# A change to a kernel

A Trainium2 kernel in Tile. Each change is traced through the code before it is run; then its result is given, and at the end why.

## The inputs

From the reference program:

~~~python
D_MODEL = 2048
BATCH = 1
SEQ = 256
DEPTH = 2
N_MIXERS = 2
ATT_GROUPS = ((128, 1), (512, 4), (2048, 16))
N_GROUPS = len(ATT_GROUPS)
HEAD_DIM = 128
HEADS_PER_GROUP = D_MODEL // HEAD_DIM
ATT_WIDTH = HEADS_PER_GROUP * HEAD_DIM
A_IN_COLS = 3 * N_GROUPS * ATT_WIDTH + ATT_WIDTH
BLOCK = 128
N_BUCKETS = 32
MAX_DISTANCE = 2048
CONV_WIDTH = 31
CONV_CH = D_MODEL
B_IN_COLS = 3 * CONV_CH
EPS = 1e-6
N_A = (DEPTH + 1) // 2
N_B = DEPTH // 2
kernel_name = "hybrid_dilated_attn_conformer_conv"
_drawn_inputs = setup_inputs
def setup_inputs(seed: int = 0) -> dict:
    key = jax.random.key(seed)
    ks = jax.random.split(key, 16)
    f32 = jnp.float32
    nrm = lambda k, shape, scale: jax.random.normal(k, shape, f32) * scale
    return {
        "x": nrm(ks[0], (BATCH, SEQ, D_MODEL), 1.0),
        "norm_g": 1.0 + nrm(ks[1], (DEPTH, D_MODEL), 0.02),
        "rel_bias": nrm(ks[2], (N_BUCKETS, N_GROUPS * HEADS_PER_GROUP), 0.3),
        "a_w_in": nrm(ks[3], (N_A, D_MODEL, A_IN_COLS), D_MODEL ** -0.5),
        "a_q_gain": 1.0 + nrm(ks[4], (N_A, N_GROUPS, HEAD_DIM), 0.02),
        "a_k_gain": 1.0 + nrm(ks[5], (N_A, N_GROUPS, HEAD_DIM), 0.02),
        "a_w_out": nrm(ks[6], (N_A, ATT_WIDTH, D_MODEL), ATT_WIDTH ** -0.5),
        "b_w_in": nrm(ks[7], (N_B, D_MODEL, B_IN_COLS), D_MODEL ** -0.5),
        "b_b_in": nrm(ks[8], (N_B, B_IN_COLS), 0.02),
        "b_conv_w": nrm(ks[9], (N_B, CONV_WIDTH, CONV_CH), CONV_WIDTH ** -0.5),
        "b_conv_b": nrm(ks[10], (N_B, CONV_CH), 0.02),
        "b_ln_g": 1.0 + nrm(ks[11], (N_B, CONV_CH), 0.02),
        "b_ln_b": nrm(ks[12], (N_B, CONV_CH), 0.02),
        "b_w_out": nrm(ks[13], (N_B, CONV_CH, D_MODEL), CONV_CH ** -0.5),
        "b_b_out": nrm(ks[14], (N_B, D_MODEL), 0.02),
    }
def setup_inputs(seed=0):
    import zlib
    import numpy as np
    out = dict(_drawn_inputs(seed))
    spreads = {}
    factors = {'norm_g': 4.993,
     'a_q_gain': 8.0,
     'a_k_gain': 8.0,
     'b_b_in': 5.621,
     'b_conv_b': 11.226,
     'b_ln_g': 28.649,
     'b_ln_b': 28.76,
     'b_b_out': 23.864}
    for name, (base, spread) in spreads.items():
        noise = np.random.default_rng([zlib.crc32(name.encode()), seed]).standard_normal(out[name].shape)
        drawn = base * np.exp(spread * noise) if base else spread * noise
        out[name] = __import__('jax').numpy.asarray(drawn.astype(out[name].dtype))
    for name, factor in factors.items():
        out[name] = (out[name] * factor).astype(out[name].dtype)
    return out
~~~

## The kernel

This version passes the check below.

~~~python
import math
from contextlib import ExitStack
import numpy as np
import concourse.bass as bass
import concourse.tile as tile
from concourse import mybir
from concourse.masks import make_identity
from concourse._compat import with_exitstack
F32 = mybir.dt.float32
F32R = mybir.dt.float32r
AF = mybir.ActivationFunctionType
ALU = mybir.AluOpType
AX = mybir.AxisListType
P = 128
D = 2048
S = 256
KT = D // P
NH = 16
NG = 3
DILATION = (1, 4, 16)
WINDOW = (128, 512, 2048)
NSET = 8
CG = 5
TAPS = 31
EPS = 1e-6
NEG = -1.0e30
N_BUCKETS = 32
MAX_DISTANCE = 2048
V_G0, V_G1, V_QG, V_KG, V_BIN = 0, 16, 32, 35, 38
V_CB, V_LG, V_LB, V_BO, V_CW = 86, 102, 118, 134, 150
V_N = V_CW + KT * TAPS
V_HEAD = V_BIN
@with_exitstack
def hybrid_kernel(ctx: ExitStack, tc: tile.TileContext, x_perm, x_tok, x_nat, vecs, rel, onehot, maskrow,
                  w_in, w_out, v_in, v_out, b_out, out):
    nc = tc.nc
    cpool = ctx.enter_context(tc.tile_pool(name="cpool", bufs=1))
    wpool = ctx.enter_context(tc.tile_pool(name="wpool", bufs=5))
    bpool = ctx.enter_context(tc.tile_pool(name="bpool", bufs=1))
    dram = ctx.enter_context(tc.tile_pool(name="dram", bufs=1, space=bass.MemoryType.DRAM))
    psum = ctx.enter_context(tc.tile_pool(name="psum", bufs=1, space=bass.MemoryType.PSUM))
    ctx.enter_context(tc.manual_schedule())
    def bank(tag, name, bufs):
        return psum.tile([P, 512], F32, tag=tag, name=name, bufs=bufs)
    turns = {"acc": 0, "t": 0}
    ring = [0, 1, 2, 3]
    def acc_tile(name):
        turns["acc"] += 1
        return bank(f"acc{ring[turns['acc'] % len(ring)]}", name, 1)
    def t_tile(name, i=None):
        if i is None:
            turns["t"] += 1
            i = turns["t"] % 2
        return bank(f"t{i}", name, 1)
    N_A = NSET * CG * 8
    N_WO = N_A + 2 * KT
    N_VI = N_WO + 6 * KT
    N_ALL = N_VI + 2 * KT
    LEAD = 3
    steps = {}
    def at(n, fn, *args):
        steps.setdefault(n, []).append((fn, args))
    NGLU = 8
    NB = 12
    def source(n):
        if n < N_A:
            return w_in[n]
        if n < N_WO:
            return w_out[n - N_A]
        if n < N_VI:
            return v_in[n - N_WO]
        return v_out[n - N_VI]
    def low_engine(n):
        if n < N_WO + 12:
            return nc.gpsimd if N_A + 3 <= n < N_A + 16 else nc.vector
        if n < N_VI - 3:
            return nc.gpsimd
        return nc.vector if n % 3 == 1 else nc.gpsimd
    staged = {}
    def new_chunk(n):
        raw = wpool.tile([P, 1024], F32, tag="raw", name=f"raw{n}")
        hi = wpool.tile([P, 1024], F32R, tag="hi", name=f"hi{n}")
        lo = wpool.tile([P, 1024], F32R, tag="lo", name=f"lo{n}")
        staged[n] = hi, lo
        return raw, hi, lo
    def stage(n):
        raw, hi, lo = new_chunk(n)
        if n < 8:
            xr = load_x(n)
        nc.sync.dma_start(raw, source(n))
        if n < LEAD:
            split_halves(n, raw, hi, lo, xr)
            return
        nc.scalar.copy(hi, raw)
        if n < 8:
            split_x(n, xr)
        low_engine(n).tensor_tensor(lo, raw, hi.bitcast(F32), op=ALU.subtract)
    def split_halves(n, raw, hi, lo, xr):
        for i in range(2):
            sl = slice(i * 512, (i + 1) * 512)
            nc.scalar.copy(hi[:, sl], raw[:, sl])
            x_split(2 * n + i, xr[:, i, :])
            nc.vector.tensor_tensor(lo[:, sl], raw[:, sl], hi[:, sl].bitcast(F32), op=ALU.subtract)
    vec = cpool.tile([P, V_N], F32, name="vec")
    ident = cpool.tile([P, P], F32, name="ident")
    ones = cpool.tile([P, 1], F32, name="ones")
    nhalf = cpool.tile([P, 4], F32, name="nhalf")
    nc.gpsimd.memset(ones, 1.0)
    nc.gpsimd.memset(nhalf, -0.5)
    def rsqrt_mean(dst, src, count, n):
        nc.gpsimd.tensor_scalar(dst, src, 1.0 / count, EPS, op0=ALU.mult, op1=ALU.add)
        nc.gpsimd.tensor_tensor(dst, dst, nhalf[:, :n], op=ALU.pow)
    xh = bpool.tile([P, KT, S], F32R, tag="xh", name="xh")
    xl = bpool.tile([P, KT, S], F32R, tag="xl", name="xl")
    mixed = {}
    def open_mixed():
        mixed["h"] = bpool.tile([P, NH, S], F32R, tag="yh", name="yh")
        mixed["l"] = bpool.tile([P, NH, S], F32R, tag="yl", name="yl")
    ph1 = ExitStack()
    apool = ph1.enter_context(tc.tile_pool(name="apool", bufs=1))
    r0 = cpool.tile([P, 2], F32, name="r0")
    r0h = cpool.tile([P, 2], F32, name="r0h")
    gqk = cpool.tile([P, NG], F32, name="gqk")
    ssx = cpool.tile([P, 2, 2], F32, name="ssx")
    def x_split(k, xr):
        g0 = vec[:, V_G0 + k:V_G0 + k + 1]
        if k == 0:
            nc.vector.tensor_scalar(xh[:, k, :], xr, g0, None, op0=ALU.mult)
        else:
            nc.scalar.activation(xh[:, k, :], xr, AF.Copy, scale=g0)
        nc.vector.scalar_tensor_tensor(xl[:, k, :], xr, g0, xh[:, k, :].bitcast(F32), op0=ALU.mult, op1=ALU.subtract)
    def load_first():
        xr = apool.tile([P, 2, S], F32, tag="sc", name="xr0", bufs=2)
        nc.gpsimd.dma_start(vec[:, :V_HEAD], vecs[:, :V_HEAD])
        raw, hi, lo = new_chunk(0)
        for i in range(2):
            sl = slice(i * 512, (i + 1) * 512)
            nc.sync.dma_start(raw[:, sl], source(0)[:, sl])
            nc.scalar.dma_start(xr[:, i:i + 1], x_perm[:, i:i + 1, :])
        warm_up()
        split_halves(0, raw, hi, lo, xr)
    def load_x(c):
        xr = apool.tile([P, 2, S], F32, tag=("sc", "pr")[c % 2], name=f"xr{c}", bufs=2)
        nc.sync.dma_start(xr, x_perm[:, c * 2:(c + 1) * 2, :])
        return xr
    def split_x(c, xr):
        for i in range(2):
            x_split(c * 2 + i, xr[:, i, :])
    def load_tokens(i):
        if i == 0:
            mixed["x"] = bpool.tile([P, 4, D // 2], F32, tag="yh", name="x_tok")
        nc.sync.dma_start(mixed["x"][:, i, :], x_tok[i])
    def token_squares(i):
        xt = mixed["x"][:, i, :]
        nc.scalar.activation(xt, xt, AF.Square, accum_out=ssx[:, i % 2, i // 2:i // 2 + 1])
    def warm_up():
        ps = t_tile("ps_warm")
        for i in range(20):
            nc.tensor.transpose(ps[:, (i % 4) * P:(i % 4 + 1) * P], ident, ident)
        e = cpool.tile([P, 4], F32, name="e_warm")
        nc.scalar.activation(e, nhalf, AF.Exp)
    def token_sums(ps, c0, src):
        for b in range(2):
            nc.tensor.matmul(ps[:, c0 + b:c0 + b + 1], lhsT=src[:, b * P:(b + 1) * P], rhs=ones, start=True, stop=True)
    for i in range(4):
        at(4 + i, load_tokens, i)
        at(7 + i, token_squares, i)
    def first_norm():
        mixed.clear()
        st = cpool.tile([P, 2], F32, name="st_r0")
        nc.vector.tensor_tensor(st, ssx[:, :, 0], ssx[:, :, 1], op=ALU.add)
        rsqrt_mean(r0, st, D, 2)
        nc.gpsimd.tensor_scalar(r0h, r0, 0.5, 0.0, op0=ALU.mult, op1=ALU.add)
        nc.vector.scalar_tensor_tensor(gqk, vec[:, V_QG:V_QG + NG], P ** -0.5, vec[:, V_KG:V_KG + NG],
                                       op0=ALU.mult, op1=ALU.mult)
        nc.sync.dma_start(vec[:, V_HEAD:], vecs[:, V_HEAD:])
    btab = dram.tile([NH, 4096], F32, name="btab")
    brow = {}
    def bias_load(part):
        if part == 0:
            brow["rb"] = apool.tile([N_BUCKETS, NG * NH], F32, name="rb")
            nc.sync.dma_start(brow["rb"], rel)
            brow["oh"] = bpool.tile([N_BUCKETS, 4096], F32, tag="yl", name="oh")
            nc.sync.dma_start(brow["oh"], onehot)
        else:
            brow["row"] = bpool.tile([NH, 4096], F32, tag="yh", name="row")
            nc.sync.dma_start(brow["row"], bass.AP(tensor=maskrow.tensor, offset=maskrow.offset, ap=[[0, NH], [1, 4096]]))
    def bias_split(f):
        if f == 0:
            brow["hi"] = apool.tile([N_BUCKETS, NG * NH], F32R, name="rb_hi")
            brow["lo"] = apool.tile([N_BUCKETS, NG * NH], F32R, name="rb_lo")
            nc.scalar.copy(brow["hi"], brow["rb"])
            nc.vector.tensor_tensor(brow["lo"], brow["rb"], brow["hi"].bitcast(F32), op=ALU.subtract)
        brow["oh_r"] = apool.tile([N_BUCKETS, 1024], F32R, tag="pp", name=f"oh_r{f}", bufs=1)
        nc.scalar.copy(brow["oh_r"], brow["oh"][:, f * 1024:(f + 1) * 1024])
    def bias_rows(f, half):
        ps = t_tile(f"ps_b{f}_{half}")
        for g, c0, c1 in (((0, 0, 512),), ((1, 0, 256), (2, 256, 512)))[half]:
            for i, part in enumerate(("hi", "lo")):
                nc.tensor.matmul(ps[:NH, c0:c1], lhsT=brow[part][:, g * NH:(g + 1) * NH],
                                 rhs=brow["oh_r"][:, half * 512 + c0:half * 512 + c1], start=i == 0, stop=i == 1)
        row = brow["row"][:, f * 1024 + half * 512:f * 1024 + (half + 1) * 512]
        nc.vector.tensor_tensor(row, ps[:NH, :], row, op=ALU.add)
    def bias_store(f):
        sl = slice(f * 1024, (f + 1) * 1024)
        nc.scalar.dma_start(btab[:, sl], brow["row"][:, sl])
    for i in range(2):
        at(11 + i, bias_load, i)
    for f, e in enumerate((17, 21, 23, 25)):
        at(e - 1, bias_split, f)
        at(e, bias_rows, f, 0)
        at(e + 1, bias_rows, f, 1)
        at(e + 2, bias_store, f)
    biases = {}
    def load_bias(head):
        bt = apool.tile([P, 2, 512], F32, tag="bt", name=f"bt{head}", bufs=2)
        base = btab[:, :]
        for f in range(4):
            src = bass.AP(tensor=base.tensor, offset=base.offset + head * 4096 + f * 1024,
                          ap=[[1, 64], [128, 8], [1, 64]])
            p0 = (f % 2) * 64
            nc.sync.dma_start(bt[p0:p0 + 64, f // 2, :].rearrange("p (s i) -> p s i", s=8), src)
        biases[head] = bt
    acc_a = {}
    def project(n):
        hi, lo = staged.pop(n)
        cg, kc = divmod(n, 8)
        if kc == 0:
            acc_a[cg] = [acc_tile(f"acc{cg}_{b}") for b in range(2)]
        acc = acc_a[cg]
        order = [(b, p) for b in range(2) for p in range(3)]
        if n < 8:
            order.sort(key=lambda x: x[1])
        for i in range(2):
            k = kc * 2 + i
            wh, wl = hi[:, i * 512:(i + 1) * 512], lo[:, i * 512:(i + 1) * 512]
            for b, p in order:
                sl = slice(b * P, (b + 1) * P)
                nc.tensor.matmul(acc[b], lhsT=(xl if p == 1 else xh)[:, k, sl], rhs=wl if p == 2 else wh,
                                 start=k == 0 and p == 0, stop=k == KT - 1 and p == 2)
    class Set:
        pass
    sets = [Set() for _ in range(NSET)]
    for hs in range(NSET):
        sets[hs].qk, sets[hs].qn, sets[hs].rq, sets[hs].pq, sets[hs].pp = {}, {}, {}, {}, {}
        sets[hs].pz, sets[hs].gz = {}, {}
        sets[hs].hs = hs
    def qk_sums(hs, g):
        acc = acc_a[hs * CG + g]
        for b in range(2):
            n = f"{hs}_{g}_{b}"
            sq = apool.tile([P, 4, P], F32, tag="sq", name=f"sq{n}", bufs=2)
            nc.scalar.activation(sq, acc[b].rearrange("p (c d) -> p c d", c=4), AF.Square, scale=r0[:, b:b + 1])
            ss = apool.tile([P, 4], F32, tag="ss", name=f"ss{n}", bufs=2)
            nc.vector.tensor_reduce(ss, sq, op=ALU.add, axis=AX.X)
            rq = apool.tile([P, 4], F32, tag="rq", name=f"rq{n}", bufs=2)
            rsqrt_mean(rq, ss, P, 4)
            nc.gpsimd.tensor_scalar(rq, rq, r0[:, b:b + 1], 0.0, op0=ALU.mult, op1=ALU.add)
            sets[hs].rq[g, b] = rq
    def qk_norm(hs, g):
        acc = acc_a.pop(hs * CG + g)
        for b in range(2):
            qn = apool.tile([P, 4, P], F32, tag="qn", name=f"qn{hs}_{g}_{b}", bufs=2)
            nc.vector.tensor_tensor(qn, acc[b].rearrange("p (c d) -> p c d", c=4),
                                    sets[hs].rq[g, b][:, :, None].to_broadcast([P, 4, P]), op=ALU.mult)
            sets[hs].qn[g, b] = qn
    def qk_turn(hs, g, b):
        ps = t_tile(f"psq{hs}_{g}_{b}").rearrange("p (c d) -> p c d", c=4)
        qn = sets[hs].qn.pop((g, b))
        for c in range(4):
            nc.tensor.transpose(ps[:, c, :], qn[:, c, :], ident)
        sets[hs].pq[g, b] = ps
    def qk_split(hs, g, b):
        if b == 0:
            sets[hs].qk[g] = apool.tile([P, 4, 2, S], F32R, tag="qk", name=f"qk{hs}_{g}", bufs=3)
        qk = sets[hs].qk[g]
        ps = sets[hs].pq.pop((g, b))
        sl = slice(b * P, (b + 1) * P)
        qh, ql, kh, kl = qk[:, 0:2, 0, sl], qk[:, 0:2, 1, sl], qk[:, 2:4, 0, sl], qk[:, 2:4, 1, sl]
        nc.scalar.copy(qh, ps[:, 0:2])
        nc.scalar.activation(kh, ps[:, 2:4], AF.Copy, scale=gqk[:, g:g + 1])
        nc.vector.tensor_tensor(ql, ps[:, 0:2], qh.bitcast(F32), op=ALU.subtract)
        nc.vector.scalar_tensor_tensor(kl, ps[:, 2:4], gqk[:, g:g + 1], kh.bitcast(F32), op0=ALU.mult, op1=ALU.subtract)
    def v_split(hs, part, width):
        acc = acc_a[hs * CG + 3 + part]
        out_ = []
        for b in range(2):
            vh = apool.tile([P, width], F32R, tag=f"vh{part}", name=f"vh{hs}_{part}_{b}", bufs=2)
            vl = apool.tile([P, width], F32R, tag=f"vl{part}", name=f"vl{hs}_{part}_{b}", bufs=2)
            nc.scalar.activation(vh, acc[b][:, :width], AF.Copy, scale=r0[:, b:b + 1])
            nc.vector.scalar_tensor_tensor(vl, acc[b][:, :width], r0[:, b:b + 1], vh.bitcast(F32),
                                           op0=ALU.mult, op1=ALU.subtract)
            out_.append((vh, vl))
        if part == 0:
            sets[hs].v01 = out_
        else:
            sets[hs].v2 = out_
    def z_take(hs):
        acc = acc_a.pop(hs * CG + 4)
        sets[hs].zs = []
        for b in range(2):
            zs = apool.tile([P, S], F32, tag="zs", name=f"zs{hs}_{b}", bufs=2)
            nc.scalar.activation(zs, acc[b][:, 256:512], AF.Copy, scale=r0h[:, b:b + 1])
            sets[hs].zs.append(zs)
    def z_gate(hs, b):
        zs = sets[hs].zs[b]
        e = apool.tile([P, S], F32, tag="e", name=f"e{hs}_{b}", bufs=2)
        nc.scalar.activation(e, zs, AF.Tanh)
        nc.vector.scalar_tensor_tensor(zs, e, 1.0, zs, op0=ALU.add, op1=ALU.mult)
    class Unit:
        pass
    def scores(u):
        sl = slice(u.b * P, (u.b + 1) * P)
        u.ps = bank("s", f"s{u.n}", 1)
        u.py = t_tile(f"sy{u.n}").rearrange("p (g c k) -> p g c k", g=2, c=2)
        q, k = u.set.qk[0][:, u.h], u.set.qk[0][:, 2 + u.h]
        for n, (i, j) in enumerate(((0, 0), (0, 1), (1, 0))):
            nc.tensor.matmul(u.ps[:, :S], lhsT=q[:, i, sl], rhs=k[:, j, :], start=n == 0, stop=n == 2)
        for g in range(2):
            q, k = u.set.qk[1 + g][:, u.h], u.set.qk[1 + g][:, 2 + u.h]
            nc.tensor.matmul(u.py[:, g], lhsT=q[:, 0, sl], rhs=k[:, :, sl], start=True, stop=False, skip_group_check=True)
            nc.tensor.matmul(u.py[:, g, 0, :], lhsT=q[:, 1, sl], rhs=k[:, 0, sl], start=False, stop=True,
                             skip_group_check=True)
    def softmax(u):
        sc = apool.tile([P, 512], F32, tag="sc", name=f"sc{u.n}", bufs=2)
        u.m = apool.tile([P, 4], F32, tag="m", name=f"m{u.n}", bufs=4)
        bias = biases[u.head][:, u.b, :].rearrange("p (s i) -> p s i", s=8)[:, :, ::-1]
        s8 = sc.rearrange("p (s i) -> p s i", s=8)
        s4 = sc[:, S:].rearrange("p (g k) -> p g k", g=2)
        nc.vector.tensor_tensor(s8[:, 0:4], u.ps[:, :S].rearrange("p (s i) -> p s i", s=4), bias[:, 0:4], op=ALU.add)
        nc.vector.tensor_tensor(s8[:, 4:8].rearrange("p (g s) i -> p g s i", g=2),
                                u.py[:, :, 0, :].rearrange("p g (s i) -> p g s i", s=2),
                                bias[:, 4:8].rearrange("p (g s) i -> p g s i", g=2), op=ALU.add)
        nc.vector.tensor_tensor(s4, s4, u.py[:, :, 1, :], op=ALU.add)
        nc.vector.tensor_reduce(u.m[:, 1:2], sc, op=ALU.max, axis=AX.X, negate=True)
        u.pr = apool.tile([P, 4, P], F32, tag="pr", name=f"pr{u.n}", bufs=2)
        nc.scalar.activation(u.pr.rearrange("p a b -> p (a b)"), sc, AF.Exp, bias=u.m[:, 1:2], accum_out=u.m[:, 2:3])
    def weigh(u):
        nc.vector.reciprocal(u.m[:, 3:4], u.m[:, 2:3])
        zs = u.set.zs[u.b][:, u.h * P:(u.h + 1) * P]
        nc.vector.tensor_scalar(zs, zs, u.m[:, 3:4], None, op0=ALU.mult)
    def turn(u):
        u.pt = t_tile(f"pt{u.n}").rearrange("p (c q) -> p c q", c=4)
        for c in range(4):
            nc.tensor.transpose(u.pt[:, c, :], u.pr[:, c, :], ident)
    def split(u):
        if u.b == 0:
            u.set.pp[u.h] = apool.tile([P, 4, 4, P], F32R, tag="pp", name=f"pp{u.n}", bufs=1)
        pp = u.set.pp[u.h]
        hi, lo = pp[:, :, 1 + u.b, :], pp[:, :, 3 * u.b, :]
        nc.scalar.copy(hi, u.pt)
        nc.vector.tensor_tensor(lo, u.pt, hi.bitcast(F32), op=ALU.subtract)
    def values(st, h):
        pp, v01, v2 = st.pp.pop(h), st.v01, st.v2
        st.po = bank("o", f"o{st.hs}_{h}", 1)
        po = st.po
        cs = slice(h * P, (h + 1) * P)
        for i in range(2):
            vh, vl = v01[i]
            nc.tensor.matmul(po, lhsT=vh[:, cs], rhs=pp[:, i, :, :], start=i == 0, stop=False, skip_group_check=True)
            nc.tensor.matmul(po[:, P:3 * P], lhsT=vl[:, cs], rhs=pp[:, i, 1:3, :], start=False, stop=False,
                             skip_group_check=True)
        for b in range(2):
            q0 = (1 + b) * P
            for i, ((vh, vl), col) in enumerate(((v01[b], 2 + h), (v2[b], h))):
                cs = slice(col * P, (col + 1) * P)
                nc.tensor.matmul(po[:, 2 * b * P:2 * (b + 1) * P], lhsT=vh[:, cs], rhs=pp[:, 2 + i, 2 * b:2 * b + 2, :],
                                 start=False, stop=False, skip_group_check=True)
                nc.tensor.matmul(po[:, q0:q0 + P], lhsT=vl[:, cs], rhs=pp[:, 2 + i, 1 + b, :],
                                 start=False, stop=i == 1, skip_group_check=True)
    def gated(st, h):
        po = st.po.rearrange("p (c q) -> p c q", c=4)
        xs = apool.tile([P, 2, P], F32, tag="xs", name=f"xs{st.hs}_{h}", bufs=1)
        st.y = apool.tile([P, 2, P], F32, tag="y", name=f"y{st.hs}_{h}", bufs=2)
        nc.scalar.copy(xs, po[:, 0:4:3, :])
        nc.vector.tensor_tensor(st.y, po[:, 1:3, :], xs, op=ALU.add)
        nc.vector.tensor_tensor(st.y, st.y, st.gz.pop(h), op=ALU.mult)
    def y_split(st, h):
        head = 2 * st.hs + h
        src = st.y.rearrange("p b (f i) -> p (b f) i", f=2)
        if not mixed:
            open_mixed()
        hi = mixed["h"][:, head, :].rearrange("p (i f) -> p f i", f=4)
        lo = mixed["l"][:, head, :].rearrange("p (i f) -> p f i", f=4)
        nc.scalar.copy(hi, src)
        nc.vector.tensor_tensor(lo, src, hi.bitcast(F32), op=ALU.subtract)
    def z_turn(st, h):
        st.pz[h] = t_tile(f"pz{st.hs}_{h}")
        for b in range(2):
            nc.tensor.transpose(st.pz[h][:, b * P:(b + 1) * P], st.zs[b][:, h * P:(h + 1) * P], ident)
    def z_put(st, h):
        st.gz[h] = apool.tile([P, 2, P], F32, tag="gz", name=f"gz{st.hs}_{h}", bufs=2)
        nc.scalar.copy(st.gz[h].rearrange("p b q -> p (b q)"), st.pz.pop(h)[:, :2 * P])
    for hs in range(NSET):
        n0 = hs * CG * 8
        last = hs == NSET - 1
        for h in range(2):
            at(n0 + 34 + 2 * h, load_bias, 2 * hs + h)
        for g in range(NG):
            e = n0 + g * 8 + 7
            if e == 7:
                at(e + 4, first_norm)
                e += 4
            at(e + 1, qk_sums, hs, g)
            at(e + 3, qk_norm, hs, g)
            late = 2 * (hs > 0 and g == 0)
            at(e + late + 4, qk_turn, hs, g, 0)
            at(e + late + 5, qk_split, hs, g, 0)
            at(e + 3 * late // 2 + 5, qk_turn, hs, g, 1)
            at(e + 3 * late // 2 + 6, qk_split, hs, g, 1)
        at(n0 + 32, v_split, hs, 0, 512)
        e = n0 + 39
        at(e + 1 - last, v_split, hs, 1, 256)
        at(e + 1 - last, z_take, hs)
        at(e + 2 + last, z_gate, hs, 0)
        at(e + 3 + 2 * last, z_gate, hs, 1)
        for i in range(4):
            u = Unit()
            u.set, u.h, u.b, u.head, u.n = sets[hs], i // 2, i % 2, 2 * hs + i // 2, f"{hs}_{i}"
            t = e + 1 + 2 * i if last else e + 3 + 3 * i
            for dt, fn in ((0, scores), (1, softmax), (2, weigh), (3, turn), (4, split)):
                at(t + dt, fn, u)
            if u.b == 1:
                at(t + 5, values, sets[hs], u.h)
                if last and u.h == 0:
                    t += 2
                at(t + 4, z_turn, sets[hs], u.h)
                at(t + 5, z_put, sets[hs], u.h)
                at(t + 6 - (last and u.h == 0), gated, sets[hs], u.h)
                at(t + 7 - (last and u.h == 0), y_split, sets[hs], u.h)
    oacc = {}
    def three(acc, xh_, xl_, wh, wl, first, last):
        nc.tensor.matmul(acc, lhsT=xh_, rhs=wh, start=first, stop=False)
        nc.tensor.matmul(acc, lhsT=xl_, rhs=wh, start=False, stop=False)
        nc.tensor.matmul(acc, lhsT=xh_, rhs=wl, start=False, stop=last)
    def pair(accs, hi, lo, kc, mh, ml, blocks_first):
        order = [(i, b) for i in range(2) for b in range(2)]
        if blocks_first:
            order.sort(key=lambda x: x[1])
        for i, b in order:
            k, cs, ts = 2 * kc + i, slice(i * 512, (i + 1) * 512), slice(b * P, (b + 1) * P)
            three(accs[b], mh[:, k, ts], ml[:, k, ts], hi[:, cs], lo[:, cs], k == 0, k == KT - 1)
    def project_out(n, n0, mh, ml, tag):
        hi, lo = staged.pop(n)
        m = n - n0
        if m < KT:
            if m == 0:
                for cg in range(2):
                    oacc[cg] = [acc_tile(f"{tag}{cg}_{b}") for b in range(2)]
            for cg in range(2):
                cs = slice(cg * 512, (cg + 1) * 512)
                for b in range(2):
                    ts = slice(b * P, (b + 1) * P)
                    three(oacc[cg][b], mh[:, m, ts], ml[:, m, ts], hi[:, cs], lo[:, cs], m == 0, m == KT - 1)
            return
        cg, kc = divmod(m, 8)
        if kc == 0:
            oacc[cg] = [acc_tile(f"{tag}{cg}_{b}") for b in range(2)]
        pair(oacc[cg], hi, lo, kc, mh, ml, kc == 7)
    f = Set()
    def load_residual():
        f.x1 = bpool.tile([P, 2, D], F32, tag="xh", name="x1")
        for q in range(4):
            sl = slice(q * 512, (q + 1) * 512)
            at(N_A + 1 + 2 * q, nc.sync.dma_start, f.x1[:, :, sl], x_nat[:, :, sl])
    def open_second():
        ph1.close()
        f.pool = ctx.enter_context(tc.tile_pool(name="fpool", bufs=1))
        f.hh = f.pool.tile([P, KT, S], F32R, name="hh")
        f.hl = f.pool.tile([P, KT, S], F32R, name="hl")
        f.bo = f.pool.tile([P, 2 * D], F32, tag="gate", name="bo")
        f.d = bpool.tile([P, KT, S], F32, tag="xl", name="d")
        f.ss1 = f.pool.tile([P, 2, 4], F32, name="ss1")
        f.mu = f.pool.tile([P, S], F32, name="mu")
        f.sb = f.pool.tile([P, 512], F32, name="sb")
    def residual(cg):
        for b in range(2):
            xs = f.x1[:, b, cg * 512:(cg + 1) * 512]
            nc.vector.tensor_tensor(xs, oacc[cg][b], xs, op=ALU.add)
        oacc.pop(cg)
    def square_sum(cg):
        for b in range(2):
            sq = f.pool.tile([P, 512], F32, tag="ev", name=f"sq1_{cg}_{b}", bufs=4)
            nc.scalar.activation(sq, f.x1[:, b, cg * 512:(cg + 1) * 512], AF.Square, accum_out=f.ss1[:, b, cg:cg + 1])
    def x_turn(q):
        f.pt[q] = t_tile(f"px{q}").rearrange("p (c t) -> p c t", c=2)
        for c in range(2):
            for b in range(2):
                ct = 2 * q + c
                nc.tensor.transpose(f.pt[q][:, c, b * P:(b + 1) * P], f.x1[:, b, ct * P:(ct + 1) * P], ident)
    def h_split(q):
        ps = f.pt.pop(q)
        for c in range(2):
            ct = 2 * q + c
            g1 = vec[:, V_G1 + ct:V_G1 + ct + 1]
            nc.scalar.activation(f.hh[:, ct, :], ps[:, c], AF.Copy, scale=g1)
            nc.vector.scalar_tensor_tensor(f.hl[:, ct, :], ps[:, c], g1, f.hh[:, ct, :].bitcast(F32),
                                           op0=ALU.mult, op1=ALU.subtract)
    f.pt = {}
    at(N_A, load_residual)
    at(N_A + 14, open_second)
    for cg, e in enumerate((N_A + 15, N_A + 15, N_A + 23, N_A + 31)):
        at(e, residual, cg)
        e += 2 * (cg == 1)
        at(e + 1, square_sum, cg)
        for i in range(2):
            at(e + 1 + i, x_turn, 2 * cg + i)
            at(e + 2 + i, h_split, 2 * cg + i)
    def spread(ps, c0, col):
        for b in range(2):
            nc.tensor.matmul(ps[:, c0 + b * P:c0 + (b + 1) * P], lhsT=col[:, b:b + 1].to_broadcast([P, P]), rhs=ident,
                             start=True, stop=True)
    def r1_sums():
        st = f.pool.tile([P, 2], F32, name="st_r1")
        nc.vector.tensor_reduce(st, f.ss1, op=ALU.add, axis=AX.X)
        f.r1 = f.pool.tile([P, 2], F32, name="r1")
        rsqrt_mean(f.r1, st, D, 2)
    def bias_fetch():
        nc.sync.dma_start(f.bo[:, :D], bass.AP(tensor=b_out.tensor, offset=b_out.offset, ap=[[0, P], [1, D]]))
    def bias_add(b):
        nc.vector.tensor_tensor(f.x1[:, b, :], f.x1[:, b, :], f.bo[:, :D], op=ALU.add)
        if b == 1:
            f.gate = f.pool.tile([P, KT, S], F32, tag="gate", name="gate")
    at(N_WO + 1, r1_sums)
    at(N_WO - 4, bias_fetch)
    at(N_WO + 4, bias_add, 0)
    at(N_WO + 6, bias_add, 1)
    acc_b, ev_b, ps_g = {}, {}, {}
    def project_b(n):
        hi, lo = staged.pop(n)
        g, kc = divmod(n - N_WO, 8)
        if kc == 0:
            if g == 0:
                ring[:] = [i for i in ring if i != 3]
                open_convolution()
            acc_b[g] = [acc_tile(f"b{g}_{b}") for b in range(2)]
        pair(acc_b[g], hi, lo, kc, f.hh, f.hl, kc in (0, 7))
    def open_convolution():
        f.sums = bank("acc3", "sums", 1)
        f.chains = [bank("s", "c0", 1), bank("o", "c1", 1)]
        f.u = []
        for i in range(2):
            u = bpool.tile([P, 8, TAPS - 1 + S], F32, tag=("yh", "yl")[i], name=f"u{i}")
            nc.gpsimd.memset(u[:, :, :TAPS - 1], 0.0)
            f.u += [u[:, j, :] for j in range(8)]
    def take_group(g):
        accs = acc_b.pop(g)
        ev_b[g] = []
        for b in range(2):
            ev = f.pool.tile([P, 512], F32, tag="ev", name=f"ev{g}_{b}", bufs=4)
            nc.scalar.activation(ev, accs[b], AF.Copy, scale=f.r1[:, b:b + 1])
            ev_b[g].append(ev)
    def turn_group(g, part, t):
        ps = ps_g[g, part] = t_tile(f"pg{g}_{part}", t).rearrange("p (c t) -> p c t", c=2)
        for c in range(2):
            for b in range(2):
                ct = 2 * part + c
                nc.tensor.transpose(ps[:, c, b * P:(b + 1) * P], ev_b[g][b][:, ct * P:(ct + 1) * P], ident)
    line = []
    HALF_J = 6
    CHUNK = 2.72
    clock = [0.0]
    def busy(us):
        clock[0] += us
    def run_line(now):
        clock[0] = max(clock[0], now)
        while line and clock[0] < now + CHUNK:
            cost, fn, args = line.pop(0)[1:]
            fn(*args)
            busy(cost)
    def glu(g):
        pa, pg = ps_g.pop((g, 0)), ps_g.pop((g, 1))
        ev_b.pop(g)
        for c in range(2):
            j = 2 * g + c
            tg = f.pool.tile([P, S], F32, tag="tg", name=f"tg{j}", bufs=2)
            nc.scalar.activation(tg, pg[:, c], AF.Sigmoid, bias=vec[:, V_BIN + 16 + j:V_BIN + 17 + j])
            nc.vector.scalar_tensor_tensor(f.u[j][:, TAPS - 1:], pa[:, c], vec[:, V_BIN + j:V_BIN + j + 1], tg,
                                           op0=ALU.add, op1=ALU.mult)
            busy(0.4)
            at(f.n + 1, conv_line, j, f.u[j])
    def conv_line(j, u):
        c = []
        cw = V_CW + j * TAPS
        before = [i for i, x in enumerate(line) if x[0] == ("merge", j - 2)]
        first = (("first", j), 0.0, conv_first, (j, u, cw, c))
        if before:
            line.insert(before[0] + 1, first)
        else:
            conv_first(j, u, cw, c)
        for t in range(2, TAPS):
            line.append((("tap", j), 0.41, conv_tap, (u, cw, c, t)))
        line.append((("merge", j), 0.7, conv_merge, (j, c)))
    def conv_first(j, u, cw, c):
        c += [ps[:, j % 2 * S:(j % 2 + 1) * S] for ps in f.chains]
        nc.scalar.activation(c[0], u[:, 0:S], AF.Identity, scale=vec[:, cw:cw + 1], bias=vec[:, V_CB + j:V_CB + j + 1])
        nc.scalar.activation(c[1], u[:, 1:1 + S], AF.Copy, scale=vec[:, cw + 1:cw + 2])
    def conv_tap(u, cw, c, t):
        nc.vector.scalar_tensor_tensor(c[t % 2], u[:, t:t + S], vec[:, cw + t:cw + t + 1], c[t % 2],
                                       op0=ALU.mult, op1=ALU.add)
    def conv_merge(j, c):
        half = f.pool.tile([P, S], F32, tag="half", name=f"half{j}", bufs=2)
        if j <= HALF_J:
            nc.scalar.copy(half, c[1])
        else:
            nc.vector.tensor_tensor(half, c[1], f.mu, op=ALU.subtract)
        nc.vector.tensor_tensor(f.d[:, j, :], c[0], half, op=ALU.add)
        if j == 0:
            nc.scalar.copy(f.sums[:, S:], f.d[:, 0, :])
        elif j < HALF_J:
            nc.vector.tensor_tensor(f.sums[:, S:], f.sums[:, S:], f.d[:, j, :], op=ALU.add)
            busy(0.36)
            if j == HALF_J - 1:
                nc.scalar.copy(f.sb[:, :S], f.sums[:, S:])
                at(f.n + 2, mid_sums)
                at(f.n + 4, mid_spread)
        elif j == HALF_J:
            nc.vector.tensor_tensor(f.d[:, :j + 1, :], f.d[:, :j + 1, :], f.mu[:, None, :].to_broadcast([P, j + 1, S]),
                                    op=ALU.subtract)
            busy(2.2)
            for i in (0, j, *range(1, j)):
                squares(i)
        else:
            squares(j)
    def mid_sums():
        token_sums(f.sums, 0, f.sb[:, :S])
        f.mc = f.pool.tile([P, 2], F32, name="mc")
        nc.vector.tensor_scalar(f.mc, f.sums[:, :2], 1.0 / (HALF_J * P), None, op0=ALU.mult)
    def mid_spread():
        spread(f.sums, 0, f.mc)
        nc.scalar.copy(f.mu, f.sums[:, :S])
    def squares(j):
        d = f.d[:, j, :]
        if j == 0:
            nc.scalar.activation(f.sums[:, :S], d, AF.Square)
            return
        sq = f.pool.tile([P, S], F32, tag="sq1", name=f"lsq{j}", bufs=8)
        nc.scalar.activation(sq, d, AF.Square)
        if j == HALF_J:
            nc.scalar.copy(f.sums[:, S:], d)
        before = [i for i, x in enumerate(line) if x[0][0] == "sum"]
        place = before[-1] + 2 if before else 3
        line.insert(min(place, len(line)), (("sum", j), 0.75 if j > HALF_J else 0.4, gather, (j, sq)))
    def gather(j, sq):
        out_ = f.sb if j == KT - 1 else f.sums
        if j > HALF_J:
            nc.vector.tensor_tensor(out_[:, S:], f.sums[:, S:], f.d[:, j, :], op=ALU.add)
        nc.vector.tensor_tensor(out_[:, :S], f.sums[:, :S], sq, op=ALU.add)
        if j == KT - 1:
            ring[:] = [0, 1, 2, 3]
            at(f.n + 1, ln_sums)
    def ln_sums():
        f.ps = t_tile("ps_ln", 0)
        token_sums(f.ps, 0, f.sb[:, S:])
        token_sums(f.ps, 2, f.sb[:, :S])
        st = f.pool.tile([P, 4], F32, name="st_ln")
        nc.vector.tensor_scalar(st, f.ps[:, :4], 1.0 / D, None, op0=ALU.mult)
        vv = f.pool.tile([P, 2], F32, name="vv")
        nc.vector.tensor_tensor(vv, st[:, :2], st[:, :2], op=ALU.mult)
        nc.vector.tensor_tensor(vv, st[:, 2:4], vv, op=ALU.subtract)
        f.rn = f.pool.tile([P, 4], F32, name="rn")
        rsqrt_mean(f.rn[:, :2], vv, 1, 2)
        nc.vector.scalar_tensor_tensor(f.rn[:, 2:4], st[:, :2], -1.0, f.rn[:, :2], op0=ALU.mult, op1=ALU.mult)
        at(f.n + 1, ln_spread)
    def ln_spread():
        f.rnb = t_tile("ps_rn", 0).rearrange("p (a b) -> p a b", a=2)
        spread(f.rnb[:, 0, :], 0, f.rn[:, 0:2])
        spread(f.rnb[:, 1, :], 0, f.rn[:, 2:4])
        f.bh = bpool.tile([P, KT, S], F32R, tag="yh", name="bh")
        f.bl = bpool.tile([P, KT, S], F32R, tag="yl", name="bl")
        f.nq = {}
        for q in range(KT // 2):
            t = max(f.n + 1 + 3 * q // 2, N_VI + 2 * q - 6)
            for dt, fn in ((0, norm), (0, norm_silu), (1, norm_gate), (1, norm_high), (2, norm_low)):
                at(t + dt, fn, q)
    def norm(q):
        js = slice(2 * q, 2 * q + 2)
        uq = f.nq[q] = bank(("s", "o")[q % 2], f"nq{q}", 1).rearrange("p (a b) -> p a b", a=2)
        for i in range(2):
            nc.vector.tensor_tensor((f.d[:, js, :], uq)[i], f.d[:, js, :], f.rnb[:, i:i + 1, :].to_broadcast([P, 2, S]),
                                    op=(ALU.mult, ALU.add)[i])
    def norm_silu(q):
        for i in range(2):
            j = 2 * q + i
            nc.scalar.activation(f.nq[q][:, i, :], f.nq[q][:, i, :], AF.Silu, scale=vec[:, V_LG + j:V_LG + j + 1],
                                 bias=vec[:, V_LB + j:V_LB + j + 1])
    def norm_gate(q):
        js = slice(2 * q, 2 * q + 2)
        nc.vector.tensor_tensor(f.nq[q], f.nq[q], f.gate[:, js, :], op=ALU.mult)
    def norm_high(q):
        js = slice(2 * q, 2 * q + 2)
        nc.scalar.copy(f.bh[:, js, :], f.nq[q])
    def norm_low(q):
        js = slice(2 * q, 2 * q + 2)
        nc.vector.tensor_tensor(f.bl[:, js, :], f.nq.pop(q), f.bh[:, js, :].bitcast(F32), op=ALU.subtract)
    def z_silu(g, part):
        ps = ps_g.pop((g, part))
        for c in range(2):
            j = 4 * (g - NGLU) + 2 * part + c
            nc.scalar.activation(f.gate[:, j, :], ps[:, c], AF.Silu, bias=vec[:, V_BIN + 32 + j:V_BIN + 33 + j])
    for g in range(NB):
        e = N_WO + 8 * g + 7
        at(e, take_group, g)
        if g < NGLU:
            at(e + 1, turn_group, g, 1, 1)
            at(e + 1, turn_group, g, 0, 0)
            at(e + 2, glu, g)
        else:
            for part in range(2):
                at(e + 1 + 2 * part, turn_group, g, part, 1)
                at(e + 2 + 2 * part, z_silu, g, part)
    def store(cg):
        accs = oacc.pop(cg)
        for b in range(2):
            o = f.pool.tile([P, 512], F32, tag="ev", name=f"ob{cg}_{b}", bufs=4)
            for h in range(1 + (cg == 3 and b == 1)):
                sl = slice(h * S, (h + 1) * S) if cg == 3 and b == 1 else slice(0, 512)
                c0 = cg * 512
                nc.vector.tensor_tensor(o[:, sl], accs[b][:, sl], f.x1[:, b, c0 + sl.start:c0 + sl.stop], op=ALU.add)
                (nc.sync, nc.scalar)[h].dma_start(out[b * P:(b + 1) * P, c0 + sl.start:c0 + sl.stop], o[:, sl])
    for cg, m in enumerate((15, 15, 23, 31)):
        at(N_VI + m, store, cg)
    make_identity(nc, ident)
    load_first()
    for n in range(1, LEAD):
        stage(n)
    for n in range(N_ALL):
        f.n = n
        if n + LEAD < N_ALL:
            stage(n + LEAD)
        if n < N_A:
            project(n)
        elif n < N_WO:
            project_out(n, N_A, mixed["h"], mixed["l"], "wo")
        elif n < N_VI:
            project_b(n)
        else:
            project_out(n, N_VI, f.bh, f.bl, "vo")
        for fn, args in steps.pop(n, ()):
            fn(*args)
        if N_WO <= n:
            run_line(CHUNK * (n - N_WO))
def _bucket(dist):
    half = N_BUCKETS // 2
    d = np.maximum(dist, 1).astype(np.float32)
    ratio = np.log(d / np.float32(half)).astype(np.float32) / np.float32(math.log(MAX_DISTANCE / half))
    large = half + (ratio * np.float32(N_BUCKETS - half)).astype(np.int32)
    return np.where(dist < half, dist, np.minimum(large, N_BUCKETS - 1))
def _bias_constants():
    onehot = np.zeros((N_BUCKETS, 4, 8, 128), np.float32)
    mask = np.full((4, 8, 128), NEG, np.float32)
    for f in range(4):
        for s in range(8):
            g = 0 if s < 4 else 1 if s < 6 else 2
            fk = s if s < 4 else 2 * (f // 2) + s % 2
            dil, win = DILATION[g], WINDOW[g]
            for j in range(127):
                dist = 4 * (j - 63) + f - fk
                if dist >= 0 and dist % dil == 0 and dist <= win:
                    mask[f, s, j] = 0.0
                    onehot[int(_bucket(np.array(dist))), f, s, j] = 1.0
    return onehot.reshape(N_BUCKETS, 4096), mask.reshape(1, 4096)
def _groups(w):
    c = w.shape[1]
    return w.reshape(8, 2, P, c, 512).transpose(3, 0, 2, 1, 4).reshape(c * 8, P, 1024)
def _out_chunks(w):
    return np.concatenate([w[:, :1024].reshape(KT, P, 1024), _groups(w[:, 1024:].reshape(D, 2, 512))])
def kernel(**inputs):
    import concourse.bacc as _bacc
    import concourse.tile as _tile
    from concourse.bass_utils import run_bass_kernel_spmd as _run
    a = {k: np.asarray(v) for k, v in inputs.items()}
    x = a["x"][0]
    arrays = {}
    arrays["x_perm"] = x.reshape(64, 4, KT, P).transpose(3, 2, 1, 0).reshape(P, KT, S)
    arrays["x_tok"] = x.reshape(64, 4, D).transpose(1, 0, 2).reshape(2, P, 2, D // 2).transpose(2, 0, 1, 3).reshape(4, P, D // 2)
    arrays["x_nat"] = x.reshape(2, P, D).transpose(1, 0, 2)
    def cols(v):
        return v.reshape(-1, P).T
    arrays["vecs"] = np.concatenate([
        cols(a["norm_g"][0]), cols(a["norm_g"][1]), a["a_q_gain"][0].T, a["a_k_gain"][0].T,
        cols(a["b_b_in"][0]), cols(a["b_conv_b"][0]), cols(a["b_ln_g"][0]), cols(a["b_ln_b"][0]),
        cols(a["b_b_out"][0]),
        a["b_conv_w"][0].reshape(TAPS, KT, P).transpose(2, 1, 0).reshape(P, KT * TAPS)], axis=1)
    arrays["rel"] = a["rel_bias"]
    arrays["onehot"], arrays["maskrow"] = _bias_constants()
    w = a["a_w_in"][0].reshape(D, 10, NSET, 2 * P)
    order = [0, 1, 3, 4, 6, 7, 2, 5, 8, 9]
    w = np.stack([w[:, o] for o in order], axis=2)
    w = w.reshape(8, 2, P, NSET, CG, 512).transpose(3, 4, 0, 2, 1, 5)
    arrays["w_in"] = w.reshape(NSET * CG * 8, P, 1024)
    arrays["w_out"] = _out_chunks(a["a_w_out"][0])
    vi = a["b_w_in"][0].reshape(D, 3, 8, 2 * P)
    ag = vi[:, :2].transpose(0, 2, 1, 3).reshape(D, 8, 512)
    arrays["v_in"] = _groups(np.concatenate([ag, vi[:, 2].reshape(D, 4, 512)], axis=1))
    arrays["v_out"] = _out_chunks(a["b_w_out"][0])
    arrays["b_out"] = a["b_b_out"]
    arrays = {k: np.ascontiguousarray(v) for k, v in arrays.items()}
    nc = _bacc.Bacc("TRN2", target_bir_lowering=False, num_devices=1)
    args = [nc.dram_tensor(k, v.shape, mybir.dt.from_np(v.dtype), kind="ExternalInput").ap() for k, v in arrays.items()]
    args.append(nc.dram_tensor("out_t", (S, D), F32, kind="ExternalOutput").ap())
    with _tile.TileContext(nc) as tc:
        hybrid_kernel(tc, *args)
    r = _run(nc, [arrays], core_ids=[0])
    got = np.asarray(r.results[0]["out_t"])
    return got[None]
~~~

## The check

Each version is built for the chip and then run in the instruction-level simulator with its race detector on. The run must end, and the outputs must be finite and agree with the reference within bounds. A version can fail by a data race, a semaphore race, a deadlock, NaN or inf, wrong values, a read of memory that it has not written, or a refusal by the build. The simulator fills memory that was never written with NaN and refuses most reads of bytes that still belong to an earlier tile. Tile gives a tile its slot at its first write; tiles of one tag take their slots in the order in which the code first writes them, while other ready work may be reordered; a deadlock over slots is found when the kernel is built.

## Change 1, to the kernel above

~~~diff
--- before.py
+++ after.py
@@ -590,7 +590,7 @@
             conv_first(j, u, cw, c)
         for t in range(2, TAPS):
             line.append((("tap", j), 0.41, conv_tap, (u, cw, c, t)))
-        line.append((("merge", j), 0.7, conv_merge, (j, c)))
+        line.append((("merge", j), 0.8, conv_merge, (j, c)))
     def conv_first(j, u, cw, c):
         c += [ps[:, j % 2 * S:(j % 2 + 1) * S] for ps in f.chains]
         nc.scalar.activation(c[0], u[:, 0:S], AF.Identity, scale=vec[:, cw:cw + 1], bias=vec[:, V_CB + j:V_CB + j + 1])
@@ -612,8 +612,9 @@
             busy(0.36)
             if j == HALF_J - 1:
                 nc.scalar.copy(f.sb[:, :S], f.sums[:, S:])
-                at(f.n + 2, mid_sums)
-                at(f.n + 4, mid_spread)
+                at(f.n + 1, token_sums, f.sums, 0, f.sb[:, :S])
+                at(f.n + 2, mid_spread)
+                at(f.n + 3, nc.scalar.copy, f.mu, f.sums[:, :S])
         elif j == HALF_J:
             nc.vector.tensor_tensor(f.d[:, :j + 1, :], f.d[:, :j + 1, :], f.mu[:, None, :].to_broadcast([P, j + 1, S]),
                                     op=ALU.subtract)
@@ -622,13 +623,10 @@
                 squares(i)
         else:
             squares(j)
-    def mid_sums():
-        token_sums(f.sums, 0, f.sb[:, :S])
-        f.mc = f.pool.tile([P, 2], F32, name="mc")
-        nc.vector.tensor_scalar(f.mc, f.sums[:, :2], 1.0 / (HALF_J * P), None, op0=ALU.mult)
     def mid_spread():
-        spread(f.sums, 0, f.mc)
-        nc.scalar.copy(f.mu, f.sums[:, :S])
+        mc = f.pool.tile([P, 2], F32, name="mc")
+        nc.vector.tensor_scalar(mc, f.sums[:, :2], 1.0 / (HALF_J * P), None, op0=ALU.mult)
+        spread(f.sums, 0, mc)
     def squares(j):
         d = f.d[:, j, :]
         if j == 0:
~~~

### Trace

1. Hunks, in order.
 - `conv_line`: the cost of a `("merge", j)` entry goes from 0.7 to 0.8. It touches only `clock`, hence the step at which each line entry is emitted.
 - `conv_merge`, at `j == HALF_J - 1`: `mid_sums` at n+2 and `mid_spread` at n+4 become `token_sums` at n+1, `mid_spread` at n+2 and a ScalarE copy into `f.mu` at n+3. Touched: `f.sums` (bank acc3), `f.sb`, `f.mu`.
 - `mid_sums` is removed. `mid_spread` now makes `mc` ([128, 2]), writes it on VectorE and spreads it. The copy leaves the function.

2. Middle sums: who writes before each read? Merge 5 emits `nc.scalar.copy(f.sb[:, :S], f.sums[:, S:])` at step n, inside `run_line`, after `steps.pop(n)`. Entries at n+1 are therefore still met. At n+1 `token_sums(f.sums, 0, f.sb[:, :S])` writes columns 0 and 1. At n+2 `mc` reads those columns, then `spread` writes columns 0 to 255. At n+3 the copy reads these into `f.mu`. Each producer is emitted before its consumer, and Tile derives the waits, including the write of columns 0:2 after `mc` has read them.

3. Operands: the matmuls take fp32 from SBUF and write PSUM. `mc` has one PSUM input on VectorE. The copy is PSUM to SBUF on ScalarE. All are legal. A `start=True` matmul clears written-bits over the bank but not data, as the Trainium skill's PSUM page states. The sum in `f.sums[:, S:]` therefore stays readable, and no later matmul accumulates on it.

4. Can merge 6 read `f.mu` too early, or can its squares overwrite columns 0:S before the copy? Between merge 5 and merge 6 lie 0.8 + 0.36 + 29 × 0.41 = 13.05 of clock. At 2.72 per step that is at least four steps. Merge 6 is thus at n+4 or later, while the copy is emitted at n+3. `squares(0)`, which overwrites `f.sums[:, :S]`, follows merge 6. This closes on the emission order.

5. The cost 0.8: `run_line(now)` pops an entry while `clock[0] < now + CHUNK`, so an entry whose start clock is t is emitted at offset floor(t / 2.72) from N_WO. The first two lines are appended by `glu(0)` at offset 9 for offset 10. At offset 9 the 0.8 of `busy` gives 21.76 + 0.8 = 22.56, absorbed by `max` to 24.48. At offset 10 the clock is 27.2.

6. Does the line ever run empty, making the extra cost harmless? Groups arrive every 8 steps, or 21.76, at offsets 10, 18, ..., 66. Each brings two lines of 11.89 + 0.8, or 25.38, already more than 21.76. The backlog grows, so nothing is absorbed and every merge's extra 0.1 reaches the end.

7. Total to the end of the last gather, before the change:
 - taps 16 × 29 × 0.41 = 190.24;
 - merges 16 × 0.7 = 11.2;
 - sums: j = 1..6 at 0.4 is 2.4, and j = 7..15 at 0.75 is 6.75;
 - `busy(0.36)` for j = 1..5 is 1.8, and `busy(2.2)` once;
 - `glu` groups 1..7: 14 × 0.4 = 5.6.

 The sum is 220.19. Sum 15 is inserted by merge 15, when the earlier lines are exhausted, so it is last. Its start is 27.2 + 220.19 − 0.75 = 246.64, and 246.64 / 2.72 = 90.68: offset 90.

8. After the change the merges cost 12.8, so the start is 248.24. 248.24 / 2.72 = 91.26: offset 91. The last `gather` moves one step later. Does the rest leave a spare step?

9. Chain from the gather: `at(f.n + 1, ln_sums)`, then `at(f.n + 1, ln_spread)`, then `t = max(f.n + 1 + 3 * q // 2, N_VI + 2 * q - 6)`, with `norm_low` at t + 2. N_VI = N_WO + 96.
 - Before: gather 90, `ln_sums` 91, `ln_spread` 92, q = 0 at t = max(93, 90) = 93, `norm_high` 94, `norm_low` 95.
 - After: gather 91, `ln_sums` 92, `ln_spread` 93, t = 94, `norm_high` 95, `norm_low` 96.

10. The consumer: at n = N_VI, offset 96, the main loop calls `project_out(n, N_VI, f.bh, f.bl, "vo")` before `for fn, args in steps.pop(n, ())`. With m = 0 it takes `if m < KT` and runs `three(...)` with `ml[:, m, ts]`, which reads `f.bl[:, 0, :]` as stationary operand for both token blocks and both column groups. `norm_low(0)` is emitted only afterwards in that same step.

11. Could another line write `f.bl` first? It is created in `ln_spread` under tag "yl", and its only writer is `norm_low`. No `norm_low` precedes q = 0. So the first access in program order to this tile is a read. A tile receives its slot at its first write, so at that read the tile has had no write and the slot's earlier owner is `u1`. Dependencies follow program order, so Tile cannot move the later write ahead of the read; it would treat it as a write after a read.

12. Other places: `f.bh` for q = 0 is written at offset 95, in time. q = 1 has t = max(95, 92) = 95, low at 97, needed at 98. q = 2 has t = 97, low at 99, needed at 100. q = 3 has low at 100, needed at 102. k = 1 is read at offset 97, after `norm_low(0)`. The ring returns to four banks at offset 91, before the `vo` accumulators at 96. Gate group 11 ends at offset 99, before q = 6 or 7 needs it at 104 or later. Only chunk N_VI is hit.

13. Weighing: the reworked middle sums stay ordered. The cost constant delays the final gather across a step boundary, and the schedule had no spare step. The first output-projection chunk then reads `f.bl` before any write, on every schedule, since emission order is fixed by Python. The forecast is an unwritten read of `f.bl`. A builder objection to a tile read before it has a slot would be the same event in another form, less likely to be classed otherwise.

Verdict before the run: it reads memory that it has not written, or goes out of bounds (chance of passing: 4 in 100).

### Result

The version read memory that it had not written, or went out of bounds.

~~~text
RuntimeError: Attempt to read data for sbuf tensor bl_11858 (id: 1968) accessed memory that's potentially conflicting with
  - u1_9267 (line 543, id: 1609)
~~~

## Trying a fix

Steps 8 to 11 found this fault. `bl_11858` is `bl`, read at offset 96 before `norm_low(0)`; `u1_9267` is the earlier owner of tag "yl". This repair writes `f.bl` one step earlier: `norm_low` moves from t + 2 to t + 1, keeping the cost 0.8.

~~~diff
--- before.py
+++ after.py
@@ -670,5 +670,5 @@
         for q in range(KT // 2):
             t = max(f.n + 1 + 3 * q // 2, N_VI + 2 * q - 6)
-            for dt, fn in ((0, norm), (0, norm_silu), (1, norm_gate), (1, norm_high), (2, norm_low)):
+            for dt, fn in ((0, norm), (0, norm_silu), (1, norm_gate), (1, norm_high), (1, norm_low)):
                 at(t + dt, fn, q)
     def norm(q):
~~~

With q = 0 at t = 94, `norm_high` and then `norm_low` are emitted at offset 95, before `project_out` at 96. For q = 1 the low part comes at 96, needed at 98; later pairs also arrive in time. The order inside one step keeps gate, high, low, and `f.nq` is popped last. No tile or slot is added. The remaining risk is a second fault in the reworked middle sums, whose traced order holds. Chance of passing: 93 in 100.

The patched version passed the check.

The passing run confirms the cause. The patch cures the fault: for q = 0 a real write of `f.bl` is emitted at offset 95, ahead of the read at 96, and the whole change stays. It gives up the step between `norm_high` and `norm_low`, in which other VectorE work could be emitted. The merge cost is another place to mend, not tested alone. The patched version was not run on a chip.

## Why change 1 failed

The deciding rule is Tile's: dependencies follow emission order, so a read emitted first cannot wait for a later write. Before change 1 the position of the last `gather`, together with the offsets of the steps chained to it, put `norm_low` for q = 0 at offset 95, ahead of the read at 96. The start of that `gather` at 246.64 lay 0.88 of clock below the next step's boundary at 247.52, and the change adds 1.6.

The result on a chip would be wrong (inferred, not run): TensorE would multiply leftover bytes of the earlier tile instead of the low part.

The trace in hindsight. The forecast was right. Steps 7 to 10 decided it: the total of 220.19, the starts 246.64 and 248.24, offsets 90 and 91, and `norm_low` at 96 against a consumer that runs before the steps of its own offset. All of these recount. Step 11 named the earlier owner of the slot correctly. The result settles the doubt in step 13 about the form of the failure: the build went through and the read was refused. Step 4 also recounts: 13.05 of clock is at least four steps, so the copy into `f.mu` at n+3 precedes merge 6. The patched version keeps the reworked middle sums and the cost 0.8, so that gap is unchanged.

To carry over. When a change alters a cost or an offset in a schedule modelled in Python, recompute the emission step of each write that it can move, and compare it with its first consumer, noting whether that consumer runs before or after the deferred calls of the same step.
